# A change to a kernel

A Trainium2 kernel in raw Bass. Each change is traced through the code before it is run; then its result is given, and at the end why.

## The inputs

From the reference program:

~~~python
D_MODEL = 1024
BATCH = 1
SEQ = 256
DEPTH = 1
CHUNK = 64
Q_BLOCK = 128
EPS = 1e-6
MLA_HEADS = 8
QK_NOPE = 64
QK_ROPE = 32
QK_HEAD = QK_NOPE + QK_ROPE
V_HEAD = 64
Q_LORA = 256
KV_LORA = 128
ROPE_THETA = 10000.0
LRU_WIDTH = 1024
LRU_BLOCKS = 8
LRU_BW = LRU_WIDTH // LRU_BLOCKS
CONV_WIDTH = 4
LRU_C = 8.0
PEER_HEADS = 8
N_KEYS = 128
N_EXPERTS = N_KEYS * N_KEYS
PEER_DKEY = 256
PEER_HALF = PEER_DKEY // 2
PEER_TOPK = 16
TOKEN_BLOCK = 128
IN_COLS = Q_LORA + KV_LORA + QK_ROPE + 2 * LRU_WIDTH + 2 * D_MODEL
IN_SPLITS = [Q_LORA, Q_LORA + KV_LORA, Q_LORA + KV_LORA + QK_ROPE,
             Q_LORA + KV_LORA + QK_ROPE + LRU_WIDTH,
             Q_LORA + KV_LORA + QK_ROPE + 2 * LRU_WIDTH]
N_HEADS_ATTN = 8
HEAD_DIM = 64
ATTN_WIDTH = N_HEADS_ATTN * HEAD_DIM
MOBA_BLOCK = 256
MOBA_TOPK = 3
Q_CHUNK = 32
ROPE_THETA_2 = 500000.0
ROT_DIM = HEAD_DIM // 4
CONV_WIDTH_2 = 512
CONV_K = 3
N_BRANCH = 2
N_GROUPS = 4
EXPERTS_PER_GROUP = 8
TOPK_IN_GROUP = 2
N_MOD = 6
def setup_inputs(seed=0):
    out = dict(first_inputs(seed))
    for name, value in second_inputs(seed + 1).items():
        if name != "x":
            out[name + "_2"] = value
    return out
def setup_inputs(seed=0):
    import zlib
    import numpy as np
    out = dict(_drawn_inputs(seed))
    spreads = {}
    factors = {'norm1_g': 6.223,
     'q_a_norm_g': 8.0,
     'kv_a_norm_g': 8.0,
     'q_norm_g': 8.0,
     'k_norm_g': 8.0,
     'conv_b': 4.096,
     'b_rg': 8.0,
     'b_ig': 7.972,
     'norm2_g': 15.865,
     'g_norm1_2': 5.715,
     'g_norm2_2': 28.944,
     'g_q_2': 64.0,
     'g_k_2': 64.0,
     'conv_b_2': 64.0,
     'b_rg_2': 64.0,
     'b_re_2': 64.0}
    for name, (base, spread) in spreads.items():
        noise = np.random.default_rng([zlib.crc32(name.encode()), seed]).standard_normal(out[name].shape)
        drawn = base * np.exp(spread * noise) if base else spread * noise
        out[name] = __import__('jax').numpy.asarray(drawn.astype(out[name].dtype))
    for name, factor in factors.items():
        out[name] = (out[name] * factor).astype(out[name].dtype)
    return out
~~~

## The kernel

This version passes the check below. Parts that the changes do not touch are left out, as marked.

~~~python
import math
from contextlib import ExitStack
import numpy as np
import concourse.bass as bass
from concourse import mybir
from concourse.alu_op_type import AluOpType as ALU
F32 = mybir.dt.float32
I32 = mybir.dt.int32
U32 = mybir.dt.uint32
ACT = mybir.ActivationFunctionType
AX = mybir.AxisListType
P = 128
T = 256
TT = T // P
D = 1024
DC = D // P
# ... lines 17 to 23 left out
PH = 8
NKEY = 128
TOPK = 16
NEXP = 32
# ... lines 28 to 30 left out
OVER = 16
NSLOT = 6
SLAB = 4096
NROW = 8
NPAIR = TT * PH
# ... lines 36 to 88 left out
def constants():
# ... lines 90 to 92 left out
    parts.append(("ident", (p == j)))
    parts.append(("ones", np.ones((P, P))))
    parts.append(("before", (p < j)))
# ... lines 96 to 98 left out
    parts.append(("bound1", np.concatenate([chunked, full, chunked], 1)))
    parts.append(("bound2", np.concatenate([causal, full, causal], 1)))
    parts.append(("slot4", np.broadcast_to(np.arange(P) % SLOTS, (P, P))))
# ... lines 102 to 104 left out
    parts.append(("fold", fold))
    parts.append(("iota32", np.broadcast_to(np.arange(32), (P, 32))))
    freq1 = (1.0 / (np.float32(10000.0) ** (np.arange(0, ROT1, 2, dtype=np.float32) / np.float32(ROT1)))).astype(np.float32)
    parts.append(("freq", np.broadcast_to(freq1, (P, 16))))
    freq2 = (np.float32(500000.0) ** (-np.arange(0, ROT2, 2, dtype=np.float32) / np.float32(ROT2))).astype(np.float32)
    ang = (np.arange(T, dtype=np.float32)[:, None] * freq2[None, :]).astype(np.float32).reshape(TT, P, 8).transpose(1, 0, 2)
    parts.append(("cos2", np.cos(ang.astype(np.float64)).reshape(P, 16)))
    parts.append(("sin2", np.sin(ang.astype(np.float64)).reshape(P, 16)))
# ... lines 113 to 116 left out
    return where, np.ascontiguousarray(np.concatenate([np.asarray(a, np.float32) for _, a in parts], 1))
def attention_plan(tag, fill):
    out = [(f"{tag}qT{i}", "A" if i % 2 else "D", []) for i in range(8)]
    out.append((f"{tag}S0", "D", []))
    for h in range(HEADS):
        if h + 1 < HEADS:
            out.append((f"{tag}S{h + 1}", "D", []))
        if h < HEADS - 1:
            out += fill.get(h, [])
        if h == 4:
            out.append((f"{tag}O0", "D", []))
        out.append((f"{tag}PT{h}", "A", []))
        if h == 5:
            out.append((f"{tag}AT0", "A", []))
# ... lines 131 to 133 left out
def first_fill():
    fill = {h: [(f"mg{4 + h}", "A", [f"in_mg{2 + h // 2}"] if h % 2 else [])] for h in range(4)}
    for i, h in enumerate((4, 5, 6, 7)):
# ... lines 137 to 143 left out
def make_plan():
    pl = [("ss1", "D", []), ("cq", "D", []), ("ckr", "D", ["in_small"]), ("lx0", "D", []), ("sscq", "D", [])]
# ... lines 146 to 155 left out
    pl += [("pq0", "A", []), ("ht0", "A", []), ("ht1", "A", []), ("sc0", "A", []), ("ht2", "A", []), ("ht3", "A", [])]
    for h in range(1, PH):
        pl += [(f"pq{h}", "A", [f"w_query{h // 2}"] if h % 2 else []), (f"sc{h}", "A", ["keys"] if h == PH - 1 else [])]
# ... lines 159 to 170 left out
    pl += [("rt0", "D", []), ("rt1", "D", [])] + [(f"hu{i}", "A", []) for i in range(4)]
    pl += [("pos", "D", []), ("cnt", "D", [])]
    return pl
def bank_plan(plan):
    banks, turn = [], 0
    tail = {"rt0": 4, "rt1": 5, "hu0": 0, "hu1": 1, "hu2": 2, "hu3": 3, "pos": 7, "cnt": 6}
    for name, _, _ in plan:
        if name in tail:
            banks.append(tail[name])
        elif name[:2] in ("ht", "acc"[:2]) and name[-1] in "0123" and name[:-1] in ("ht", "acc"):
            banks.append(int(name[-1]))
        elif name[:2] in ("pq", "sc") and name[2:].isdigit():
            banks.append(4 + turn % 4)
            turn += 1
        else:
            banks.append(len(banks) % 8)
    before, last = [], {}
    for n, b in enumerate(banks):
        before.append(last.get(b))
        last[b] = n
# ... lines 191 to 195 left out
def program(nc, g, out, ctx):
# ... lines 197 to 199 left out
    NCST = max(b for _, b in CST.values())
    def sb(name, shape, dt=F32):
        return ctx.enter_context(nc.sbuf_tensor(name, shape, dt))
    def sem(name):
        return ctx.enter_context(nc.semaphore(name))
    slabs = sb("weight_slabs", [P, NSLOT, SLAB])
    rows = sb("gathered_rows", [P, 4, 2 * D])
    xT = sb("xT", [P, DC, T])
    hT = sb("hT", [P, DC, T])
    cols = sb("columns", [P, NCOL])
    rowv = sb("row_vectors", [P, NROWV])
    cst = sb("constants_sb", [P, NCST])
    mod = sb("modulation", [P, 2, 48])
    amul = sb("amul", [P, 4, DC])
    crow = sb("silu_c_rows", [P, D])
# ... lines 215 to 222 left out
    zero = sb("zero", [P, P])[:, :]
    posf = sb("positions_f32", [P, TT])
    work = sb("work", [P, 10324])
    def view(at, n, pat=None, **kw):
        a = work[:, at:at + n]
        return a.rearrange(pat, **kw) if pat else a
    rows_flat = rows[:, :, :].rearrange("p a b -> p (a b)")
    def slot_view(q):
        return slabs[:, q, :] if q < NSLOT else rows_flat[:, 4096 * (NSLOT + 1 - q):4096 * (NSLOT + 2 - q)]
    def C(name, n=None):
        a, b = COL[name]
        return cols[:, a:b] if n is None else cols[:, a + n:a + n + 1]
    def K(name):
        a, b = CST[name]
        return cst[:, a:b]
# ... lines 238 to 241 left out
    ps = [ctx.enter_context(nc.psum_tensor(f"bank{i}", [P, 512], F32)) for i in range(8)]
    PLAN = make_plan()
    INDEX = {name: n for n, (name, _, _) in enumerate(PLAN)}
    BANK, BEFORE = bank_plan(PLAN)
    def evacs(engine, last_index):
        return sum(1 for _, e, _ in PLAN[:last_index + 1] if e == engine)
    chunk_ready = sem("chunk_ready")
    emptied = {"A": sem("chunk_emptied_by_scalar"), "D": sem("chunk_emptied_by_vector")}
    def bank(name):
        return ps[BANK[INDEX[name]]]
    def wait_emptied(eng, name):
        n = INDEX[name]
        e = PLAN[n][1]
        eng.wait_ge(emptied[e], evacs(e, n))
    NORMS = {n: i + 1 for i, n in enumerate(("n1", "lora", "aqk", "n2", "n3", "bqk", "n4"))}
    def cols_of(w, a, b):
        return w[:, a:b].rearrange("(c p) n -> p c n", p=P)
    def slab3(c, n):
        return lambda s: s[:, 0:c * n].rearrange("p (c n) -> p c n", n=n)
    SL = slabs_layout()
    slot_of = {}
    for n, entry in enumerate(SL):
        slot_of[entry[0]] = n % NSLOT
# ... lines 265 to 267 left out
    late = late[late.index("in2_0"):]
    for n, name in enumerate(late):
        slot_of[name] = cycle[n % NSLOT]
    MOE_SLOT = [cycle[(len(late) + q) % NSLOT] for q in range(6)]
    SL += [("moe2_w1", SLAB)] + [(f"moe{e}_{w}", SLAB) for e in range(2) for w in ("w1", "w3", "w2")] + [("moe2_w3", SLAB)]
    A0 = QC + KVC + KRC
    for q in range(6):
        slot_of[f"moe{q // 3}_{('w1', 'w3', 'w2')[q % 3]}"] = MOE_SLOT[q]
    slot_of["moe2_w1"], slot_of["moe2_w3"] = NSLOT, NSLOT + 1
    SLAB_AT = {name: n for n, (name, _) in enumerate(SL)}
    SLOT = [slot_of[name] for name, _ in SL]
    slab_before, last_in = [], {}
    for n, (name, _) in enumerate(SL):
        slab_before.append(last_in.get(SLOT[n]))
        last_in[SLOT[n]] = name
    slab_done = {s: n for n, (_, _, done) in enumerate(PLAN) for s in done}
    loads_of_slot, slab_value = [0] * (NSLOT + 2), []
    for n in range(len(SL)):
# ... lines 286 to 297 stand in the diff
    act_step = sem("act_step")
    zero_ready = sem("zero_ready")
    silu_ready, square_ready = sem("silu_ready"), sem("square_ready")
    var_ready, std_ready = sem("var_ready"), sem("std_ready")
    scaled_ready, h_ready = sem("scaled_ready"), sem("h_ready")
    trig_arg, trig_done = sem("trig_arg"), sem("trig_done")
    lora_sq, lora_ready = sem("lora_squares"), sem("lora_ready")
    lam_exp = sem("lambda_exp")
    lru_const = sem("lru_constants")
    conv_ready = sem("conv_ready")
    gate_val = sem("gate_value")
    decay_ready, decay_sq = sem("decay_ready"), sem("one_minus_a2")
    input_scale = sem("input_scale")
    lru_root = sem("lru_root")
    rec_ready = sem("rec_ready")
    qk_in, qk_square, qk_ready = sem("qk_in"), sem("qk_square"), sem("qk_ready")
    bias_ready, exp_ready = sem("max_ready"), sem("exp_ready")
    y_ready, x_ready, x_part = sem("y_ready"), sem("x_ready"), sem("x_part_ready")
    stored = sem("stored")
# ... lines 317 to 319 left out
    row_in = [sem(f"row{k}_gathered") for k in range(NROW)]
    row_free = [sem(f"row{k}_free") for k in range(NROW)]
# ... lines 322 to 326 left out
    m_pwt, m_w2, m_comb = sem("moe_place_turned"), sem("moe_w2_done"), sem("moe_combined")
    pick_ready, x4_out, xt_out = sem("moe_pick_ready"), sem("moe_x4_out"), sem("moe_xt_out")
    hp_out, silu_out, hid_ready = sem("moe_hp_out"), sem("moe_silu_out"), sem("moe_hidden_ready")
    place_ready, placeT_out = sem("moe_place_ready"), sem("moe_placeT_out")
    y0_out, y1_out = sem("moe_y0_out"), sem("moe_y1_out")
# ... lines 332 to 337 left out
    cq = rows_flat[:, 6400:6912].rearrange("p (c t) -> p c t", c=2)
# ... lines 339 to 365 left out
    sc = view(0, 4096, "p (h n) -> p h n", h=PH)
# ... lines 367 to 370 left out
    hot = view(6400, 512, "p (s k j) -> p s k j", s=2, k=TOPK)
    carrier = view(9188, 1)
    stage = view(6912, 256)
    diag = view(7168, NROW * P, "p (k n) -> p k n", k=NROW)
# ... lines 375 to 382 left out
    eidx = view(8192, NPAIR * TOPK, "p (b n) -> p b n", b=NPAIR).bitcast(I32)
    gsoft = view(8448, NPAIR * TOPK, "p (b n) -> p b n", b=NPAIR)
    gsum = view(8704, 2 * NPAIR, "p (b n) -> p b n", b=NPAIR)
# ... lines 386 to 388 left out
    row_at = [rows[:, k, :] for k in range(4)]
    row_at += [slabs[:, 4 + k // 2, (k % 2) * 2 * D:(k % 2 + 1) * 2 * D] for k in range(4)]
# ... lines 391 to 404 left out
    oh = view(6736, 512, "p (o e) -> p o e", o=OVER)
    oh2 = view(7248, 512, "p (o e) -> p o e", o=OVER)
    oact = view(7760, 16)
    keyb = view(7776, 100, "p (t n) -> p t n", t=TT)
    wb = view(7876, 100, "p (t n) -> p t n", t=TT)
    etabf = view(7976, 52)
    etab = view(8028, 52).bitcast(I32)
    npair_sb = etab[:, 50:51]
    oshift = view(8080, 16)
    gexp4 = view(8096, 8, "p (t n) -> p t n", t=TT)
    cntv = view(8104, 32)
    pick = view(8192, 128, "p (b t s) -> p b t s", b=2, t=TT)
    x4s = view(2816, 512)
    xts = view(3328, 512, "p (b c a s) -> p b c a s", b=2, c=4, a=2)
    hps = view(8320, 512)
    sil = view(8832, 128, "p (c s) -> p c s", c=4)
    hts = view(8960, 128, "p (c s) -> p c s", c=4)
    place = view(2560, 256, "p (t n) -> p t n", t=TT)
# ... lines 423 to 428 stand in the diff
    def _(sp):
        sp.dma_start(crow[:, :], g["c_row"].partition_broadcast(P)).then_inc(c_in, 16)
        for n, (name, words) in enumerate(SL):
            if slab_before[n] in slab_done:
                sp.wait_ge(chunk_ready, slab_done[slab_before[n]] + 1)
            if slab_before[n] in DOTTED:
                sp.wait_ge(dots_done, DOTTED.index(slab_before[n]) + 1)
            if name == "ada1":
                sp.dma_start(xT[:, :, :], g["xT"]).then_inc(x_in, 16)
                sp.dma_start(cst[:, :], g["constants"]).then_inc(consts_in, 16)
                sp.dma_start(cols[:, :], g["columns"]).then_inc(consts_in, 16)
            if name == "in_lx0":
                sp.dma_start(posn[:, :], g["pos"]).then_inc(extras_in, 16)
                sp.dma_start(rowv[:, :], g["rows"].partition_broadcast(P)).then_inc(extras_in, 16)
                sp.dma_start(wroute[:, :, :], g["w_route"]).then_inc(extras_in, 16)
            if name == "bda0":
                sp.wait_ge(dots_done, DOTTED.index("ada11") + 1)
                sp.dma_start(crow[:, :], g["c_row_2"].partition_broadcast(P)).then_inc(c_in, 16)
            if name == "in2_0":
                for k in range(NROW):
                    sp.wait_ge(row_in[k], 16 * NPAIR * TOPK // NROW)
            if name in late[4:6]:
                sp.wait_ge(chunk_ready, INDEX["acc3"] + 1)
            if name == "moe2_w1":
                sp.wait_ge(chunk_ready, INDEX["bS7"] + 1)
            if name == "moe2_w3":
                sp.wait_ge(chunk_ready, INDEX["xp3"] + 1)
            if name.startswith("moe"):
                src = g[f"{name[5:]}_moe"][int(name[3])]
            else:
                src = g["slabs"][n, :, 0:words]
            sp.dma_start(slot_view(SLOT[n])[:, 0:words], src).then_inc(slab_loaded[SLOT[n]], 16)
# ... lines 461 to 483 stand in the diff
            for par in range(2):
                e = sp.value_load(etab[0:1, bass.ds(i * 2 + par, 1)], min_val=0, max_val=NEXP - 1)
                for w in range(3):
                    slot = BLOCK_SLOTS[4 + par][w]
                    sp.wait_ge(m_w2 if w == 2 else m_w13, (i * 2 + par - 1) * (2 if w == 2 else 1))
# ... lines 489 to 497 stand in the diff
            n = INDEX[name]
            if BEFORE[n] is not None:
                wait_emptied(pe, PLAN[BEFORE[n]][0])
            return ps[BANK[n]]
        def slab(name):
            n = SLAB_AT[name]
            pe.wait_ge(slab_loaded[SLOT[n]], slab_value[n])
# ... lines 505 to 510 stand in the diff
                for k in range(nk):
                    if fresh is not None and t == 0:
                        pe.wait_ge(h_ready, DC * fresh + k + 1)
                    last = nc.tensor.matmul(b[:, t * T:(t + 1) * T], w[:, k, f0 + t * P:f0 + (t + 1) * P],
                                            rhs(k) if callable(rhs) else rhs[:, k, :], start=(k == 0), stop=(k == nk - 1))
            done(last)
        def turn4(name, src, ready=None):
            b = begin(name)
            if ready:
                pe.wait_ge(*ready)
            for q in range(4):
                last = nc.tensor.transpose(b[:, q * P:(q + 1) * P], src(q), ident)
            done(last)
        def sum_squares(name, n):
            b = begin(name)
            for k in range(DC):
                if k % 2 == 0:
                    pe.wait_ge(square_ready, 4 * n + k // 2 + 1)
                last = nc.tensor.matmul(b[:, 0:T], ones, sqx[:, k, :], start=(k == 0), stop=(k == DC - 1))
            done(last)
        def attention(tag, hd, nth, fill):
            for i in range(8):
# ... lines 533 to 538 left out
                done(last)
            def scores(h):
# ... lines 541 to 543 left out
                done(nc.tensor.matmul(b[:, P:P + T], q[:, P:T], k, start=True, stop=True))
            wait_emptied(pe, f"{tag}qT6")
            wait_emptied(pe, f"{tag}qT7")
            def weighted(grp):
# ... lines 548 to 557 left out
                done(last)
# ... lines 559 to 562 left out
            for h in range(HEADS):
                if h + 1 < HEADS:
                    scores(h + 1)
                if h < HEADS - 1:
                    fill(h)
                if h == 4:
                    weighted(0)
                b = begin(f"{tag}PT{h}")
                pe.wait_ge(exp_ready, 2 * (HEADS * nth + h + 1))
                for q in range(3):
                    last = nc.tensor.transpose(b[:, q * P:(q + 1) * P], pb[:, h % 2, q * P:(q + 1) * P], ident)
                done(last)
                if h == 5:
                    turn_heads(0)
            fill(HEADS - 1)
            weighted(1)
            fill(HEADS)
            turn_heads(1)
            fill(HEADS + 1)
            wait_emptied(pe, f"{tag}AT1")
# ... lines 583 to 588 stand in the diff
            nc.tensor.matmul(b[:, 0:T], w[:, k, QC:QC + KVC], hT[:, k, :], start=(k == 0), stop=(k == DC - 1))
        for t in range(TT):
            for k in range(DC):
                last = nc.tensor.matmul(b[:, T + t * KRC:T + (t + 1) * KRC], hT[:, k, t * P:(t + 1) * P],
                                        w[:, k, QC + KVC:A0], start=(k == 0), stop=(k == DC - 1))
        done(last)
        feature_pair("lx0", slab3(8, 512)(slab("in_lx0")), 0, hT, DC)
        b = begin("sscq")
        pe.wait_ge(lora_sq, 1)
        nc.tensor.matmul(b[:, 0:T], ones, lsq[:, 0, :], start=True, stop=False)
        nc.tensor.matmul(b[:, 0:T], ones, lsq[:, 1, :], start=False, stop=True)
        done(nc.tensor.matmul(b[:, T:2 * T], ones, lsq[:, 2, :], start=True, stop=True))
        for i in range(1, 4):
            feature_pair(f"lx{i}", slab3(8, 512)(slab(f"in_lx{i // 2}")), T * (i % 2), hT, DC)
        pe.wait_ge(lora_ready, 1)
        s = slab("qkv")
        wq = slab3(2, 768)(s)
        for t in range(TT):
            for i in range(2):
                b = begin(f"qp{t}{i}")
                for k in range(2):
                    last = nc.tensor.matmul(b[:, 0:384], cq[:, k, t * P:(t + 1) * P], wq[:, k, i * 384:(i + 1) * 384],
                                            start=(k == 0), stop=(k == 1))
                done(last)
        for t in range(TT):
            for i in range(2):
                b = begin(f"kv{t}{i}")
                done(nc.tensor.matmul(b[:, :], ckv[:, t * P:(t + 1) * P], s[:, 1536 + i * 512:2048 + i * 512],
                                      start=True, stop=True))
        s = slab("gates")
        for c in range(DC):
# ... lines 620 to 624 left out
            done(last)
        for i in range(4):
            feature_pair(f"lg{i}", slab3(8, 512)(slab(f"in_lg{i // 2}")), T * (i % 2), hT, DC)
        for i in range(4):
            feature_pair(f"mg{i}", slab3(8, 512)(slab(f"in_mg{i // 2}")), T * (i % 2), hT, DC)
        def beside(h):
            if h < 4:
                feature_pair(f"mg{4 + h}", slab3(8, 512)(slab(f"in_mg{2 + h // 2}")), T * (h % 2), hT, DC)
            elif h < HEADS:
                pe.wait_ge(rec_ready, 1)
                feature_pair(f"yl{h - 4}", slab3(8, 512)(slab(f"o_lru{(h - 4) // 2}")), T * (h % 2), gate, DC)
        attention("a", HD1, 0, beside)
        w = slab3(4, 1024)(slab("o_attn"))
# ... lines 638 to 640 left out
        for i in range(4):
            feature_pair(f"xo{i}", slab3(8, 512)(slab(f"w_out{i // 2}")), T * (i % 2), lambda k: yT[k // 2][:, k % 2, :], DC)
        sum_squares("ss2", 1)
        def query(h, a=0, z=2 * DC):
            w = slab3(8, 512)(slab(f"w_query{h // 2}"))
            b = begin(f"pq{h}") if a == 0 else bank(f"pq{h}")
            for q in range(a, z):
                p, k = divmod(q, DC)
                f0 = T * (h % 2) + p * P
                if h == 0 and p == 0:
                    pe.wait_ge(h_ready, DC + k + 1)
                last = nc.tensor.matmul(b[:, p * T:(p + 1) * T], w[:, k, f0:f0 + P], hT[:, k, :], start=(k == 0), stop=(k == DC - 1))
            if z == 2 * DC:
                done(last)
        def key_scores(h):
            keys = slab3(16, P)(slab("keys"))
            wait_emptied(pe, f"pq{h}")
            b = begin(f"sc{h}")
            for t in range(TT):
                for p in range(2):
                    q = 2 * t + p
# ... lines 662 to 667 stand in the diff
            turn4(f"ht{i}", lambda q: hT[:, 4 * half + q, t * P:(t + 1) * P])
        turn_tokens(0)
        turn_tokens(1)
        key_scores(0)
        turn_tokens(2)
        turn_tokens(3)
        query(1)
        key_scores(1)
        pe.wait_ge(zero_ready, 1)
# ... lines 677 to 703 stand in the diff
            b = begin(name)
            for k in range(DC):
                if fresh is not None:
# ... lines 707 to 712 stand in the diff
        for n, kind in enumerate(("zx", "zb")):
            for i in range(2):
                feature_pair(f"{kind}{i}", slab3(8, 512)(slab(f"in2_{3 + n}")), T * i, hT, DC)
        def beside(h):
            if h < 2:
                feature_pair(f"zc{h}", slab3(8, 512)(slab("in2_5")), T * h, hT, DC)
            else:
                feature_pair(f"zg{h - 2}", slab3(8, 512)(slab(f"in2_{6 + (h - 2) // 2}")), T * (h % 2), hT, DC)
        attention("b", HD2, 1, beside)
        w = slab3(4, 1024)(slab("w_pa"))
        for i in range(4):
            feature_pair(f"wa{i}", w, T * i, attT, 4)
        pe.wait_ge(rec_ready, 2)
        w = slab3(4, 1024)(slab("w_pb"))
        for i in range(4):
            feature_pair(f"wb{i}", w, T * i, zb, 4)
        pe.wait_ge(y_ready, 2)
# ... lines 730 to 735 stand in the diff
            for t in range(TT):
                last = nc.tensor.matmul(rt[t][:, 0:NROUTE], hT[:, k, t * P:(t + 1) * P], wroute[:, k, :], start=(k == 0), stop=(k == DC - 1))
                if k == DC - 1:
                    done(last)
# ... lines 740 to 748 stand in the diff
        nc.tensor.matmul(b[:, 0:32], before, assign[:, 0, :], start=True, stop=True)
        nc.tensor.matmul(b[:, 32:64], before, assign[:, 1, :], start=True, stop=False)
        done(nc.tensor.matmul(b[:, 32:64], ones, assign[:, 0, :], start=False, stop=True))
        b = begin("cnt")
        nc.tensor.matmul(b[:, 0:32], ones, assign[:, 0, :], start=True, stop=False)
        done(nc.tensor.matmul(b[:, 0:32], ones, assign[:, 1, :], start=False, stop=True))
        A, B, Cb, Db = ps[4], ps[5], ps[6], ps[7]
        fold = K("fold")
        def pick_tokens(par):
            for half in range(2):
                for t in range(TT):
                    j = 2 * half + t
                    last = nc.tensor.matmul(B[32 * j:32 * j + 32, :], pick[:, par, t, :], htok[:, t, half * 512:(half + 1) * 512],
                                            start=True, stop=True, tile_position=(0, 32 * j))
            last.then_inc(m_x4, 1)
        def fold_x():
            for c in range(4):
                last = nc.tensor.matmul(Db[:, T + 64 * c:T + 64 * c + 64], x4s[:, c * P:(c + 1) * P], fold, start=True, stop=True)
            last.then_inc(m_xt, 1)
        def combine(par):
# ... lines 769 to 775 stand in the diff
        wait_emptied(pe, "pos")
        fold_x()
        wait_emptied(pe, "cnt")
        def expert_block(n1, par, slots, values, first=False):
            s1, s3, s2 = slots
            v1, v3, v2 = values
            ws = [slab3(8, 512)(slot_view(s1)), slab3(8, 512)(slot_view(s3))]
            pe.wait_ge(xt_out, n1)
            pe.wait_ge(y0_out, n1)
            pe.wait_ge(slab_loaded[s1], v1)
            pe.wait_ge(slab_loaded[s3], v3)
            for q in range(4):
                for j in range(4):
                    kc = 2 * q + j % 2
                    last = nc.tensor.matmul(A[32 * j:32 * j + 32, :], xts[:, par, kc % 4, kc // 4, :], ws[j // 2][:, kc, :],
                                            start=(q == 0), stop=(q == 3), tile_position=(0, 32 * j))
            last.then_inc(m_w13, 1)
# ... lines 793 to 799 stand in the diff
            pe.wait_ge(hid_ready, n1)
            for c in range(4):
                last = nc.tensor.matmul(Cb[:, 64 * c:64 * c + 64], hps[:, c * P:(c + 1) * P], fold, start=True, stop=True)
            last.then_inc(m_fold, 1)
            pe.wait_ge(place_ready, n1)
            for t in range(TT):
                last = nc.tensor.transpose(Db[:, t * P:(t + 1) * P], place[:, t, :], ident)
            last.then_inc(m_pwt, 1)
            pe.wait_ge(x4_out, n1 + 1)
# ... lines 809 to 818 stand in the diff
            expert_block(b + 1, b % 2, BLOCK_SLOTS[b], block_value[b], first=b == 0)
        pe.wait_ge(table_ready, 1)
        npair = pe.value_load(npair_sb[0:1, :], min_val=NEXP // 2, max_val=(NEXP + OVER) // 2)
        with pe.Fori(2, npair) as i:
# ... lines 823 to 835 stand in the diff
        def take(name):
            act.wait_ge(chunk_ready, INDEX[name] + 1)
            return bank(name)
        def freed(ins):
            ins.then_inc(emptied["A"], 1)
        steps = [0]
        def link(ins):
            steps[0] += 1
            ins.then_inc(act_step, 1)
            act.wait_ge(act_step, steps[0])
        def root(n, width):
            act.wait_ge(var_ready, n)
            A(std[:, 0:width], var[:, 0:width], ACT.Sqrt).then_inc(std_ready, 1)
        def modulated(n):
            shift = mod[:, n // 2, 24 * (n % 2):24 * (n % 2) + DC]
            for c in range(DC):
                act.wait_ge(scaled_ready, DC * n + c + 1)
                A(hT[:, c, :], hT[:, c, :], ACT.Identity, bias=shift[:, c:c + 1]).then_inc(h_ready, 1)
# ... lines 854 to 864 left out
        def attention_rest(tag, hd, nth, fill):
# ... lines 866 to 871 left out
            def soft_head(h):
                act.wait_ge(bias_ready, HEADS * nth + h + 1)
                for t, (a, z) in enumerate(((0, P), (P, 3 * P))):
# ... lines 875 to 893 left out
        A(crow[:, :], crow[:, :], ACT.Silu).then_inc(silu_ready, 1)
# ... lines 895 to 931 left out
        A(crow[:, :], crow[:, :], ACT.Silu).then_inc(silu_ready, 1)
# ... lines 933 to 935 left out
        def query_out(h):
            if h >= 2:
                act.wait_ge(chunk_ready, INDEX[f"sc{h - 2}"] + 1)
# ... lines 939 to 954 left out
        for m in range(NPAIR):
            act.wait_ge(gate_ready, m + 1)
            for r in range(TOPK):
                n = m * TOPK + r
                k, col = r % NROW, n % 32
                j, h = n % (2 * TOPK), m // 2 + 2
                if h < PH and j == 2 * DC + 2:
                    query_out(h)
                if h < PH and j == 2 * DC + 6:
# ... lines 964 to 967 left out
                if n >= NROW:
                    act.wait_ge(row_free[k], n // NROW)
                A(diag[:, k, :], ident, ACT.Copy, scale=wexp[:, col:col + 1]).then_inc(diag_ready, 1)
            if m + 2 < NPAIR:
# ... lines 972 to 991 left out
        for i in range(4):
            freed(A(htok[:, i // 2, (i % 2) * 512:(i % 2 + 1) * 512], take(f"hu{i}")[:, :], ACT.Copy))
# ... lines 994 to 998 left out
        A(xts[:, 0, :, :, :], ps[7][:, T:2 * T].rearrange("p (c a s) -> p c a s", c=4, a=2), ACT.Copy).then_inc(xt_out, 1)
        def expert_block(n1, par):
            act.wait_ge(m_w13, n1)
            A(hps[:, :], ps[4][:, :], ACT.Copy).then_inc(hp_out, 1)
            act.wait_ge(m_fold, n1)
            act.wait_ge(hid_ready, n1)
            A(sil[:, :, :], ps[6][:, 0:T].rearrange("p (c a s) -> p c a s", c=4, a=2)[:, :, 0, :], ACT.Silu)\
                .then_inc(silu_out, 1)
            act.wait_ge(m_xt, n1 + 1)
            A(xts[:, 1 - par, :, :, :], ps[7][:, T:2 * T].rearrange("p (c a s) -> p c a s", c=4, a=2), ACT.Copy)\
                .then_inc(xt_out, 1)
            A(placeT[:, par, :], ps[7][:, 0:T], ACT.Copy).then_inc(placeT_out, 1)
            act.wait_ge(m_w2, n1 * 2 - 1)
            A(y4s[:, par, 0:512], ps[4][:, :], ACT.Copy).then_inc(y0_out, 1)
# ... lines 1013 to 1015 left out
        npair = act.value_load(npair_sb[0:1, :], min_val=NEXP // 2, max_val=(NEXP + OVER) // 2)
        with act.Fori(2, npair) as i:
# ... lines 1018 to 1020 left out
    def _(pool):
        for m in range(NPAIR):
            pool.wait_ge(index_ready, m + 1)
            for r in range(TOPK):
                n = m * TOPK + r
                k = r % NROW
                if n == 4:
                    pool.wait_ge(chunk_ready, INDEX["pq1"] + 1)
                if n >= NROW:
                    pool.wait_ge(row_free[k], n // NROW)
                nc.gpsimd.indirect_dma_start(
                    out=row_at[k], out_offset=None, in_=g["expert_uv"],
                    in_offset=bass.IndirectOffsetOnAxis(ap=eidx[:, m, r:r + 1], axis=0)).then_inc(row_in[k], 16)
    @block.vector
    def _(dve):
# ... lines 1036 to 1041 left out
        def take(name):
            dve.wait_ge(chunk_ready, INDEX[name] + 1)
            return bank(name)
        def freed(name, ins):
            ins.then_inc(emptied["D"], 1)
            dve.wait_ge(emptied["D"], evacs("D", INDEX[name]))
# ... lines 1048 to 1062 left out
        def scaled(n):
            for c in range(DC):
                V.scalar_tensor_tensor(out=hT[:, c, :], in0=xT[:, c, :], scalar=amul[:, n, c:c + 1], in1=rst[:, 0:T],
# ... lines 1066 to 1071 left out
        def slab_dots(name):
            n = SLAB_AT[name]
            b, at = (0, 4 * int(name[3:])) if name[0] == "a" else (1, 4 * int(name[3:]))
            dve.wait_ge(silu_ready, 1 + b)
            dve.wait_ge(slab_loaded[SLOT[n]], slab_value[n])
            for q in range(4):
                w = slabs[:, SLOT[n], q * D:(q + 1) * D]
                ins = V.tensor_tensor_reduce(out=w, in0=w, in1=crow[:, :], scale=1.0, scalar=0.0, op0=ALU.mult, op1=ALU.add,
                                             accum_out=mod[:, b, at + q:at + q + 1])
            ins.then_inc(dots_done, 1)
            dve.wait_ge(dots_done, DOTTED.index(name) + 1)
# ... lines 1083 to 1095 left out
        def qk_norm(tag, hd, nth, t, r0, half, cos, sin, gq, gk):
# ... lines 1097 to 1100 left out
            t1, t2 = qk[:, :, r0:r0 + half], qk[:, :, r0 + half:r0 + 2 * half]
            cb = cos.unsqueeze(1).to_broadcast([P, 16, half])
            sb_ = sin.unsqueeze(1).to_broadcast([P, 16, half])
            rt = [r[:, 0:16 * half].rearrange("p (h d) -> p h d", h=16) for r in rot]
# ... lines 1105 to 1149 left out
        def residual(name, b, i):
            bk = take(f"{name}{i}")
            for q in range(2):
                c = 2 * i + q
                ins = V.scalar_tensor_tensor(out=xT[:, c, :], in0=bk[:, q * T:(q + 1) * T], scalar=mod[:, b, 16 + c:17 + c],
# ... lines 1155 to 1157 left out
        V.memset(zero, 0.0).then_inc(zero_ready, 1)
# ... lines 1159 to 1211 left out
        freed("cq", V.tensor_copy(cq[:, :, :], pair(take("cq"))))
# ... lines 1213 to 1215 left out
        link(V.tensor_tensor(lsq[:, 0:2, :], cq[:, :, :], cq[:, :, :], ALU.mult))
# ... lines 1217 to 1236 left out
        for k in range(2):
            V.scalar_tensor_tensor(out=cq[:, k, :], in0=cq[:, k, :], scalar=C("q_a_norm_g", k), in1=rst[:, 0:T],
# ... lines 1239 to 1252 left out
        def recurrence_gate(c):
            dve.wait_ge(emptied["A"], evacs("A", INDEX[f"lr{c}"]))
# ... lines 1255 to 1298 left out
        def route(m, part):
            n = [0 if part == 0 else 7]
            def then(ins, plain=False):
# ... lines 1302 to 1304 left out
                if plain:
                    V.tensor_copy(carrier, zero[:, 0:1])
            def top16(lists):
                for half in range(2):
                    a, z = 8 * half, 8 * half + 8
# ... lines 1310 to 1312 left out
                    then(ins, plain=half == 0)
                    if half == 0:
# ... lines 1315 to 1325 left out
            then(V.tensor_tensor(cand.rearrange("p (a b) -> p a b", a=TOPK),
                                 stop_[:, 0, :].unsqueeze(2).to_broadcast([P, TOPK, TOPK]),
                                 stop_[:, 1, :].unsqueeze(1).to_broadcast([P, TOPK, TOPK]), ALU.add), plain=True)
            assert n[0] == 7, n[0]
        def second_half(m, then, top16):
            top16([(best, bpos, cand)])
            V.tensor_tensor(gsoft[:, m, :], best, best[:, 0:1].to_broadcast([P, TOPK]), ALU.subtract).then_inc(best_ready, 1)
# ... lines 1333 to 1335 left out
            for q in range(2):
                ins = V.tensor_tensor(hot[:, q, :, :], bhalff[:, q, :].unsqueeze(2).to_broadcast([P, TOPK, TOPK]),
                                      K("iota32")[:, 0:TOPK].unsqueeze(1).to_broadcast([P, TOPK, TOPK]), ALU.is_equal)
            then(ins)
            for q in range(2):
                ins = V.tensor_tensor(hot[:, q, :, :], hot[:, q, :, :], itopf[:, q, :].unsqueeze(1).to_broadcast([P, TOPK, TOPK]), ALU.mult)
# ... lines 1342 to 1350 left out
        def row_dot(m, r):
            n = m * TOPK + r
            k, col = r % NROW, n % 32
            dve.wait_ge(row_in[k], (n // NROW + 1) * 16)
            V.tensor_tensor_reduce(out=row_at[k][:, 0:D], in0=row_at[k][:, 0:D], in1=htok[:, m % 2, :], scale=1.0, scalar=0.0,
# ... lines 1356 to 1364 left out
        for m in range(NPAIR):
            for r in range(TOPK):
                if r == 4 and m + 2 < NPAIR:
# ... lines 1368 to 1370 left out
                if r == 12 and m + 2 < NPAIR:
                    route(m + 2, 1)
                row_dot(m, r)
            if 0 < m < NPAIR - 1:
# ... lines 1375 to 1432 left out
        for s in (y0_out, y1_out, placeT_out, hid_ready, m_pwt):
# ... lines 1434 to 1472 left out
        V.tensor_copy(x4s, ps[5][:, :]).then_inc(x4_out, 1)
# ... lines 1474 to 1509 left out
        def expert_block(n1, par, here, ahead):
# ... lines 1511 to 1513 left out
            ins.then_inc(place_ready, 1)
            dve.wait_ge(m_x4, n1 + 1)
            V.tensor_copy(x4s, ps[5][:, :]).then_inc(x4_out, 1)
            dve.wait_ge(silu_out, n1)
            V.tensor_tensor(hts[:, :, :], sil[:, :, :], ps[6][:, 0:T].rearrange("p (c a s) -> p c a s", c=4, a=2)[:, :, 1, :], ALU.mult)\
                .then_inc(hid_ready, 1)
            pick_of(par, ahead)
            dve.wait_ge(m_w2, n1 * 2)
            V.tensor_copy(y4s[:, par, 512:D], ps[5][:, :]).then_inc(y1_out, 1)
        expert_block(1, 0, slice(0, 1), slice(2, 3))
        overflow_experts()
        expert_block(2, 1, slice(1, 2), slice(3, 4))
        overflow_table()
        overflow_keys(0)
        expert_block(3, 0, slice(2, 3), slice(4, 5))
        overflow_keys(1)
        V.nop().then_inc(table_ready, 1)
        expert_block(4, 1, slice(3, 4), slice(5, 6))
        npair = dve.value_load(npair_sb[0:1, :], min_val=NEXP // 2, max_val=(NEXP + OVER) // 2)
# ... lines 1533 to 1543 stand in the diff
    a = {k: np.asarray(v) for k, v in inputs.items()}
    def per_partition(v):
        return v.reshape(-1, P).T
    COL, NCOL = columns_layout()
    columns = np.zeros((P, NCOL), np.float32)
    for name, (lo, hi) in COL.items():
        v = a[name].reshape(-1)
        columns[:, lo:hi] = per_partition(v)
    ROW, NROWV = rows_layout()
    rowv = np.zeros((NROWV,), np.float32)
    for name, (lo, hi) in ROW.items():
        rowv[lo:hi] = -BIG if name == "gap" else a[name].reshape(-1)
    arrays = {
        "xT": a["x"][0].T.reshape(DC, P, T).transpose(1, 0, 2),
        "columns": columns,
        "rows": rowv,
        "constants": constants()[1],
        "pos": a["positions"][0].reshape(TT, P).T,
        "w_route": np.concatenate([a["w_rg_2"][0], np.zeros((D, 4), np.float32), a["w_re_2"][0]], axis=1).reshape(DC, P, NROUTE).transpose(1, 0, 2),
# ... lines 1563 to 1567 left out
    for n, (name, words) in enumerate(layout):
        arrays["slabs"][n, :, 0:words] = slab_of(a, name)
    for name in ("w1", "w3", "w2"):
# ... lines 1571 to 1581 left out
~~~

## The check

Each version is built for the chip and then run in the instruction-level simulator with its race detector on. The run must end, and the outputs must be finite and agree with the reference within bounds. A version can fail by a data race, a semaphore race, a deadlock, NaN or inf, wrong values, a read of memory that it has not written, or a refusal by the build. The simulator fills memory that was never written with NaN and refuses most reads of bytes that still belong to an earlier tile. The race detector takes semaphore waits and drains, with what follows from them, as order. Queue order serves between TensorE's matmuls and transposes, except in the row-tile case below; on another engine it does not order a compute instruction's write after an earlier compute instruction's read, whatever the distance. It also counts as data races, when nothing orders them, two engines on one PSUM bank and 32-partition quadrant, reads included; two matmuls from different row tiles of one tiling mode into one bank and quadrant; and two Pool instructions in which different Q7 cores both read or both write the same 16 partitions, the cores being counted from each operand's start partition. A wait on an engine's compute instruction covers its earlier compute instructions. Most reads of SBUF or PSUM bytes last written under another tensor's name are refused, padding included.

## Change 1, to the kernel above

~~~diff
--- before.py
+++ after.py
@@ -286,12 +286,13 @@
         loads_of_slot[SLOT[n]] += 16
         slab_value.append(loads_of_slot[SLOT[n]])
     m0, m1, m2, m3, m4, m5 = MOE_SLOT
-    BLOCK_SLOTS = [(m0, m1, m2), (m3, m4, m5), (NSLOT, NSLOT + 1, m0), (m1, m2, m3), (m4, m5, m0), (m1, m2, m3)]
-    block_value = [[slab_value[SLAB_AT[f"moe{b}_{w}"]] if b < 2 or (b == 2 and w != "w2") else loads_of_slot[BLOCK_SLOTS[b][q]] + 16
-                    for q, w in enumerate(("w1", "w3", "w2"))] for b in range(4)]
-    pair_base = [max(block_value[b][q] for b in range(4) for q in range(3) if BLOCK_SLOTS[b][q] == m) for m in range(NSLOT)]
+    BLOCK_SLOTS = [(m0, m1, m2), (m3, m4, m5), (NSLOT, NSLOT + 1, NSLOT + 2), (m0, m1, m2), (m3, m4, m5), (m0, m1, m2)]
+    block_value = [[slab_value[SLAB_AT[f"moe{b}_{w}"]] for w in ("w1", "w3", "w2")] for b in range(2)]
+    block_value.append([16, 16, 48])
+    block_value.append([loads_of_slot[m] + 16 for m in (m0, m1, m2)])
+    pair_base = [loads_of_slot[m] + (16 if m in (m0, m1, m2) else 0) for m in range(NSLOT)]
     DOTTED = [f"ada{i}" for i in range(12)] + [f"bda{i}" for i in range(12)]
-    slab_loaded = [sem(f"slab{i}_loaded") for i in range(NSLOT + 2)]
+    slab_loaded = [sem(f"slab{i}_loaded") for i in range(NSLOT + 3)]
     x_in, consts_in, extras_in = sem("x_in"), sem("consts_in"), sem("extras_in")
     c_in, dots_done = sem("c_row_in"), sem("slab_dots_done")
     dve_step = sem("dve_step")
@@ -423,6 +424,11 @@
     placeT = view(2048, 512, "p (b n) -> p b n", b=2)
     y4s = view(0, 2048, "p (b n) -> p b n", b=2)
     outT = hT[:, :, :]
+    hT_flat = hT[:, :, :].rearrange("p c t -> p (c t)")
+    def w2_part(slot, j):
+        if slot < NSLOT + 2:
+            return slot_view(slot)[:, j * D:(j + 1) * D]
+        return (hT_flat[:, 0:D], hT_flat[:, D:2 * D], crow[:, :], view(9088, D))[j]
     ROUTE = 18
     block = ctx.enter_context(nc.Block())
     @block.sync
@@ -461,23 +467,25 @@
         def load(b, w, slot):
             name = ("w1_moe", "w3_moe", "w2_moe")[w]
             sp.dma_start(slabs[:, slot, :], g[name][b]).then_inc(slab_loaded[slot], 16)
+        sp.wait_ge(chunk_ready, INDEX["hu3"] + 1)
+        sp.dma_start(hT_flat, g["w2_moe"][2][:, 0:2 * D]).then_inc(slab_loaded[NSLOT + 2], 16)
+        sp.dma_start(w2_part(NSLOT + 2, 2), g["w2_moe"][2][:, 2 * D:3 * D]).then_inc(slab_loaded[NSLOT + 2], 16)
+        sp.dma_start(w2_part(NSLOT + 2, 3), g["w2_moe"][2][:, 3 * D:4 * D]).then_inc(slab_loaded[NSLOT + 2], 16)
         sp.wait_ge(m_w13, 1)
-        load(2, 2, m0)
-        load(3, 0, m1)
+        load(3, 0, m0)
+        load(3, 1, m1)
         sp.wait_ge(m_w2, 2)
-        load(3, 1, m2)
+        load(3, 2, m2)
         sp.wait_ge(m_w13, 2)
-        load(3, 2, m3)
-        load(4, 0, m4)
+        load(4, 0, m3)
+        load(4, 1, m4)
         sp.wait_ge(m_w2, 4)
-        load(4, 1, m5)
-        sp.wait_ge(m_w2, 6)
-        load(4, 2, m0)
+        load(4, 2, m5)
         sp.wait_ge(m_w13, 4)
-        load(5, 0, m1)
-        load(5, 1, m2)
+        load(5, 0, m0)
+        load(5, 1, m1)
         sp.wait_ge(m_w2, 8)
-        load(5, 2, m3)
+        load(5, 2, m2)
         sp.wait_ge(table_ready, 1)
         npair = sp.value_load(npair_sb[0:1, :], min_val=NEXP // 2, max_val=(NEXP + OVER) // 2)
         with sp.Fori(3, npair) as i:
@@ -489,9 +497,10 @@
                     name = ("w1_moe", "w3_moe", "w2_moe")[w]
                     src = g[name][bass.ds(e, 1)].rearrange("o p n -> p (o n)")
                     sp.dma_start(slabs[:, slot, :], src).then_inc(slab_loaded[slot], 16)
-        sp.wait_ge(x_ready, 1)
-        sp.dma_start(out, outT[:, :, :]).then_inc(stored, 16)
-        sp.wait_ge(stored, 16)
+        for i in range(4):
+            sp.wait_ge(x_ready, i + 1)
+            sp.dma_start(out[:, 2 * i:2 * i + 2, :], outT[:, 2 * i:2 * i + 2, :]).then_inc(stored, 16)
+        sp.wait_ge(stored, 64)
     @block.tensor
     def _(pe):
         def begin(name):
@@ -505,6 +514,12 @@
             return slabs[:, SLOT[n], :]
         def done(ins):
             ins.then_inc(chunk_ready, 1)
+        def keep_running(name, count):
+            n = INDEX[name]
+            if BEFORE[n] is not None:
+                wait_emptied(pe, PLAN[BEFORE[n]][0])
+            for _ in range(count):
+                nc.tensor.matmul(ps[BANK[n]][:, :], zero, cst[:, 0:512], start=True, stop=True)
         def feature_pair(name, w, f0, rhs, nk, fresh=None):
             b = begin(name)
             for t in range(2):
@@ -583,6 +598,8 @@
         pe.wait_ge(consts_in, 32)
         sum_squares("ss1", 0)
         w = slab3(8, A0)(slab("in_small"))
+        pe.wait_ge(dots_done, 3)
+        keep_running("cq", 3)
         feature_pair("cq", w, 0, hT, DC, fresh=0)
         b = begin("ckr")
         for k in range(DC):
@@ -662,6 +679,7 @@
                     last = nc.tensor.matmul(b[:, q * P:(q + 1) * P], qT[:, h % 2, p * T + t * P:p * T + (t + 1) * P],
                                             keys[:, 2 * h + p, :], start=True, stop=True)
             done(last)
+        keep_running("pq0", 4)
         query(0)
         def turn_tokens(i):
             t, half = divmod(i, 2)
@@ -677,27 +695,24 @@
         for i in range(4):
             wait_emptied(pe, f"ht{i}")
             nc.tensor.matmul(ps[i][:, :], zero, cst[:, 0:512], start=True, stop=False)
-        def expert_row(t, k, n):
+        def expert_row(t, k, n, closing=False):
             pe.wait_ge(diag_ready, n)
             for c in range(DC):
                 last = nc.tensor.matmul(ps[c // 2][:, (c % 2) * T + t * P:(c % 2) * T + (t + 1) * P],
-                                        row_at[k][:, D + c * P:D + (c + 1) * P], diag[:, k, :], start=False, stop=False)
-            last.then_inc(row_free[k], 1)
-        for m in range(2 * (PH - 2)):
+                                        row_at[k][:, D + c * P:D + (c + 1) * P], diag[:, k, :], start=False, stop=closing and c % 2 == 1)
+                if closing and c % 2:
+                    done(last)
+            if not closing:
+                last.then_inc(row_free[k], 1)
+        for m in range(NPAIR):
             for r in range(TOPK):
                 n = m * TOPK + r
-                expert_row(m % 2, r % NROW, n + 1)
-                j = n % (2 * TOPK)
-                if j < 2 * DC:
-                    query(m // 2 + 2, j, j + 1)
-                elif j == 2 * DC + 3:
-                    key_scores(m // 2 + 2)
-        with pe.Fori(PH - 2, PH) as i:
-            for t in range(TT):
-                for r in range(TOPK):
-                    expert_row(t, r % NROW, i * (TT * TOPK) + (t * TOPK + r + 1))
-        for i in range(4):
-            done(nc.tensor.matmul(ps[i][:, :], zero, cst[:, 0:512], start=False, stop=True))
+                expert_row(m % 2, r % NROW, n + 1, closing=n == NPAIR * TOPK - 1)
+                h, j = m // 2 + 2, n % (2 * TOPK)
+                if h < PH and j < 2 * DC:
+                    query(h, j, j + 1)
+                elif h < PH and j == 2 * DC + 3:
+                    key_scores(h)
         sum_squares("ss3", 2)
         def token_tile(name, slab_name, t, fresh=None):
             w = slab3(8, 512)(slab(slab_name))
@@ -707,6 +722,7 @@
                     pe.wait_ge(h_ready, DC * fresh + k + 1)
                 last = nc.tensor.matmul(b[:, :], hT[:, k, t * P:(t + 1) * P], w[:, k, :], start=(k == 0), stop=(k == DC - 1))
             done(last)
+        keep_running("zq0", 4)
         for n, kind in enumerate(("zq", "zk", "zv")):
             for t in range(TT):
                 token_tile(f"{kind}{t}", f"in2_{n}", t, fresh=2 if n == 0 and t == 0 else None)
@@ -730,6 +746,7 @@
         for i in range(4):
             feature_pair(f"xp{i}", slab3(8, 512)(slab(f"w_o_2{i // 2}")), T * (i % 2), lambda k: yT[k // 2][:, k % 2, :], DC)
         sum_squares("ss4", 3)
+        keep_running("rt0", 6)
         rt = [begin(f"rt{t}") for t in range(TT)]
         for k in range(DC):
             pe.wait_ge(h_ready, 24 + k + 1)
@@ -740,9 +757,6 @@
         for i in range(4):
             t, half = divmod(i, 2)
             turn4(f"hu{i}", lambda q, t=t, half=half: hT[:, 4 * half + q, t * P:(t + 1) * P])
-        for c in range(4):
-            wait_emptied(pe, f"hu{c}")
-            nc.tensor.matmul(ps[c][:, :], zero, cst[:, 0:512], start=True, stop=False)
         pe.wait_ge(assign_ready, 1)
         b = begin("pos")
         before = K("before")
@@ -769,7 +783,8 @@
             for c in range(DC):
                 last = nc.tensor.matmul(ps[c // 2][:, (c % 2) * T:(c % 2 + 1) * T], y4s[:, par, c * P:(c + 1) * P],
                                         placeT[:, par, :], start=False, stop=False)
-            last.then_inc(m_comb, 1)
+        for c in range(4):
+            wait_emptied(pe, f"hu{c}")
         pe.wait_ge(pick_ready, 1)
         pick_tokens(0)
         pe.wait_ge(x4_out, 1)
@@ -793,7 +808,10 @@
             pe.wait_ge(pick_ready, n1 + 1)
             pe.wait_ge(y1_out, n1)
             pick_tokens(1 - par)
-            if not first:
+            if first:
+                for c in range(4):
+                    nc.tensor.matmul(ps[c][:, :], zero, cst[:, 0:512], start=True, stop=False)
+            else:
                 pe.wait_ge(placeT_out, n1)
                 combine(1 - par)
             pe.wait_ge(hp_out, n1)
@@ -809,10 +827,9 @@
             fold_x()
             pe.wait_ge(hid_ready, n1 + 1)
             pe.wait_ge(slab_loaded[s2], v2)
-            w2 = slab3(4, 1024)(slot_view(s2))
             for half, bk in enumerate((A, B)):
                 for j in range(4):
-                    last = nc.tensor.matmul(bk[32 * j:32 * j + 32, :], hts[:, j, :], w2[:, j, half * 512:(half + 1) * 512],
+                    last = nc.tensor.matmul(bk[32 * j:32 * j + 32, :], hts[:, j, :], w2_part(s2, j)[:, half * 512:(half + 1) * 512],
                                             start=True, stop=True, tile_position=(0, 32 * j))
                 last.then_inc(m_w2, 1)
         for b in range(4):
@@ -823,13 +840,13 @@
             for par in range(2):
                 slots = BLOCK_SLOTS[4 + par]
                 expert_block(i * 2 + (par + 1), par, slots, [i * 16 + (pair_base[q] - 16) for q in slots])
+        pe.wait_ge(placeT_out, npair * 2 + 1)
         pe.wait_ge(y0_out, npair * 2 + 1)
-        pe.wait_ge(y1_out, npair * 2 + 1)
-        pe.wait_ge(placeT_out, npair * 2 + 1)
-        combine(1)
-        for c in range(4):
-            last = nc.tensor.matmul(ps[c][:, :], zero, cst[:, 0:512], start=False, stop=True)
-        last.then_inc(m_comb, 1)
+        for c in range(DC):
+            if c == 4:
+                pe.wait_ge(y1_out, npair * 2 + 1)
+            nc.tensor.matmul(ps[c // 2][:, (c % 2) * T:(c % 2 + 1) * T], y4s[:, 1, c * P:(c + 1) * P], placeT[:, 1, :],
+                             start=False, stop=c % 2 == 1).then_inc(m_comb, 1)
     @block.scalar
     def _(act):
         A = nc.scalar.activation
@@ -1533,11 +1550,12 @@
         with dve.Fori(2, npair) as i:
             for par in range(2):
                 expert_block(i * 2 + (par + 1), par, bass.ds(i * 2 + par, 1), bass.ds(i * 2 + (par + 2), 1))
-        dve.wait_ge(m_comb, npair * 2 + 1)
         for c in range(DC):
+            dve.wait_ge(m_comb, c + 1)
             ins = V.scalar_tensor_tensor(out=outT[:, c, :], in0=ps[c // 2][:, (c % 2) * T:(c % 2 + 1) * T], scalar=mod[:, 1, 40 + c:41 + c],
                                          in1=xT[:, c, :], op0=ALU.mult, op1=ALU.add)
-        ins.then_inc(x_ready, 1)
+            if c % 2:
+                ins.then_inc(x_ready, 1)
 def kernel(**inputs):
     import concourse.bacc as bacc
     from concourse.bass_utils import run_bass_kernel_spmd
~~~

### Trace

1. Hunks in order.
- `BLOCK_SLOTS`, `block_value`, `pair_base`: blocks now rotate over m0..m2 and m3..m5. Block 2's w2 goes to a new slot NSLOT+2, with one more semaphore.
- `w2_part`: NSLOT+2 is hT (2 x 1024 words), crow, and work[9088:10112].
- SP: three DMAs after hu3, reordered loads, and four output stores.
- PE: `keep_running` before cq, pq0, zq0 and rt0.
- PE: the expert row loop is unrolled with a `closing` row, and the old closing matmuls are gone.
- PE: zeroing of banks 0..3 moves into the first expert block. `combine` no longer increments m_comb.
- PE tail: the combine is unrolled, with one m_comb increment per c and no closing zero matmul.
- DVE tail: waits m_comb c+1 for each c, and increments x_ready on odd c.

2. Do slot values match the loads? Write L for `loads_of_slot`.
- Block 3 waits L+16 on m0, m1, m2. SP issues `load(3, 0, m0)` and `load(3, 1, m1)` after m_w13 1, when block 0's w1 and w3 have been read, and m2 after m_w2 2.
- Block 4 is i=2, par=0, and the value is 32 + pair_base - 16. For m3, pair_base is L, giving L+16, which is `load(4, 0, m3)`.
- Block 5 on m0 has pair_base L+16, giving L+32, the second extra load.
- At i=3, par=0 the SP loop waits m_w13 5 and m_w2 10, the end of block 4 (n1=5), before overwriting m3..m5. PE then expects L+32 on m3, which is correct.
- m0's second load comes after m_w13 4, hence after PE's wait for the first. Counts agree.

3. Is block 2's w2 in place? Slots NSLOT and NSLOT+1 each get one load, so 16 and 16. NSLOT+2 gets three DMAs, and only the full 48 is waited for. By the Trainium skill's DMA page, a full count means all data landed, and no intermediate value is used. Parts j=0..3 take source columns j*1024, the same as the old `slab3(4, 1024)`. Each rhs slice is [128, 512]: legal.

4. Who still uses those bytes?
- hT is read last by rt0, rt1 and hu0..hu3 on PE, and SP waits `INDEX["hu3"] + 1`.
- crow's last printed readers are the bda dots. The modulation they produce precedes the n4 norm and so hu3.
- work[9088:10112] begins exactly at the end of hts (8960+128). It contains carrier at 9188, whose printed use is in `route`, which comes before the acc banks and hu3. Lines 375 to 404 and the DVE tail are partly left out, so any other use there cannot be judged.
- outT is hT. DVE writes it after m_comb, which follows on PE the block-2 reads and their wait of 48.

5. `keep_running("cq", 3)` reads `zero`. Is it written? PE waits dots_done 3. DVE's memset is printed at the head of the DVE stream, and the dots helper is called after it as far as printed. cst is covered by consts_in 32. For pq0, zq0 and rt0 the helper waits for the previous tenant to be emptied, and the real group restarts with start=True from the same engine. It increments nothing, so chunk_ready is unaffected.

6. Row loop. n=0 is m=0, t=0, k=0, with diag_ready 1. n=191 is the last with h=7. From m=12, h=8 and no query is made. n=255 has closing True: c=1,3,5,7 stop and call done, four chunk_ready increments in acc0..acc3 order. Bank 0's last write is c=1, so acc0's signal comes after all of bank 0's writes. row_free[7] ends at 31, while the waits ask at most 255//8 = 31. That closes.

7. Zeroing in the first block. The hu emptied waits now stand before `pick_tokens(0)`, so htok is still covered. In block n1=1 the start=True matmuls into banks 0..3 come after those waits. Combine first runs in block 2. The has_written bits are set there before any start=False add.

8. Does anything wait on the m_comb increments that were dropped? The printed ACT block waits m_w13, m_fold, hid_ready, m_xt and m_w2, and y4s and placeT reuse is covered by m_w2 and m_xt following combine in PE order. The only printed waiter is DVE's tail. m_comb therefore counts 1..8 from the tail alone. Lines 1013 to 1015 are left out.

9. The tail itself. PE: `nc.tensor.matmul(ps[c // 2][:, (c % 2) * T:...], ...).then_inc(m_comb, 1)`. DVE: `dve.wait_ge(m_comb, c + 1)` then a read of `ps[c // 2]`.
- c=0: PE writes ps[0][:, 0:256], and m_comb becomes 1. DVE passes and reads ps[0][:, 0:256] on all 128 partitions.
- c=1: PE goes straight on to write ps[0][:, 256:512], all four quadrants, with no wait between c=0 and c=1.

Is there any order from DVE's read of c=0 to PE's c=1? The only PE wait inside the loop is at c=4, on y1_out, incremented earlier by DVE's last expert block, before the c=0 read. Is there an order the other way, c=1's write before the c=0 read? That would need m_comb 2, but the wait is 1. Neither holds.

The columns are disjoint, but the Trainium skill's PSUM page says a TensorE write and a VectorE read on the same bank and quadrant collide even at different addresses, and must be guarded by bank and quadrant. The check counts this as a data race too.

The same pair occurs at c=2 with c=3 in ps[1], c=4 with 5 in ps[2], and c=6 with 7 in ps[3]. The odd reads are fine: c=1's wait of 2 follows both writes of ps[0].

10. Does the store side hold? x_ready goes up on c=1,3,5,7, each covering the even c before it. SP waits i+1 and stores chunks 2i and 2i+1. stored ends at 64. That closes.

11. Weighing. Loads, values and new buffers agree, and no deadlock is seen. One fault is found: the per-c handoff at the tail splits a bank between PE's second write and DVE's first read. The missing order exists on every schedule, and the values would likely be right. The forecast is a data race on PSUM bank 0 between the c=1 matmul and DVE's c=0 read.

Verdict before the run: it fails with a data race (chance of passing: 4 in 100).

### Result

The version failed with a data race.

~~~text
PsumBankConflict: PSUM bank conflict (core 0): DVE READ(bank0) and the earlier PE WRITE(bank0) both use PSUM bank 0, partitions 0-31, and nothing orders them: the earlier instruction is PE instruction #4887 and engine DVE is only synchronized with PE instructions through #4886.
Prior Instruction I-4825 :  PE Matmult out=[dt.float32@bank0_set+256:[[512, 128], [1, 256]]] in=[dt.float32@work_set+2304:[[10324, 128], [1, 256]], dt.float32@work_set+1152:[[10324, 128], [1, 128]]] start_tensor_calc=False stop_tensor_calc=True tile_size=(128, 128) tile_position=(0, 0)  update:S[moe_combined]++1
Current Instruction I-11032 : DVE TensorScalarPtr wait:S[moe_combined]>=1 out=[dt.float32@hT_set:[[2048, 128], [1, 256]]] in=[dt.float32@bank0_set:[[512, 128], [1, 256]], dt.float32@modulation_set+88:[[96, 128], [1, 1]], dt.float32@xT_set:[[2048, 128], [1, 256]]] op0=AluOpType.mult reverse0=False op1=AluOpType.add reverse1=False apply_transpose=False is_tensor_scalar_addr=False is_scalar_tensor_tensor=True is_tensor_tensor_scan=False negate_second_output=False 
~~~

## Trying a fix

Step 9 found this: the earlier instruction, PE #4887, is the `c=1` matmul into bank 0 at +256, and the DVE read waits only `moe_combined>=1`, synchronized through #4886. Both columns' reads must follow the bank's second write, so the wait becomes 2, 4, 6, 8, covering all four banks.

~~~diff
--- before.py
+++ after.py
@@ -1552,5 +1552,5 @@
                 expert_block(i * 2 + (par + 1), par, bass.ds(i * 2 + par, 1), bass.ds(i * 2 + (par + 2), 1))
         for c in range(DC):
-            dve.wait_ge(m_comb, c + 1)
+            dve.wait_ge(m_comb, (c | 1) + 1)
             ins = V.scalar_tensor_tensor(out=outT[:, c, :], in0=ps[c // 2][:, (c % 2) * T:(c % 2 + 1) * T], scalar=mod[:, 1, 40 + c:41 + c],
                                          in1=xT[:, c, :], op0=ALU.mult, op1=ALU.add)
~~~

Each even read now follows both writes of its bank, while PE goes on only into later banks, so no pair shares a bank. The tail makes exactly eight increments and the largest wait is 8, so no new deadlock arises. What remains is a second fault behind the first: the four split stores, the hT reuse, or an unseen waiter on m_comb in left-out lines. The printed orders hold, so a pass is likely. Chance of passing: 90 in 100.

The patched version passed the check.

The pass confirms that DVE's waits of 2, 4, 6 and 8 put both reads of each bank after its second write; it was not run on a chip. The patch cures the fault and gives up only the overlap of an even `c` read with the next matmul into the same bank; the handoff per bank stays. PE's increments on even `c` now release no read by themselves; signalling on odd `c` alone, with DVE's waits renumbered 1 to 4, would serve too. The try says that both columns' reads must follow the bank's second write. For the even read that is one way of two: it could also come before that write, if PE waited for the read. The `keep_running` calls and the moved zeroing passed only together with the rest.

## Why change 1 failed

The rule that decides it is the one step 9 takes from the PSUM skill page and the check: accesses are judged by bank and 32-partition quadrant, not by column.

Before the change, the tail was protected by one DVE wait on `npair * 2 + 1`, reached only after the last matmul into all four banks.

On a chip, the page records `PSUM_COLLISION`, status 1004 and wrong read data when such accesses overlap. Whether these two overlap there was not run.

The trace in hindsight. Step 9 decided it and found the reported pair, with the same gap at c=2, 4 and 6. Recounting agrees: `row_free[7]` ends at 31, block 4 waits L+16 on m3, block 5 waits L+32 on m0, and `stored` ends at 64.

One claim is unsupported as to the chip. Step 11 says "the values would likely be right", but the PSUM page says that readers whose accesses collide mostly get wrong data; the runs give no output values of the failing version to judge by.

Steps 4, 5 and 8 rested partly on left-out lines: other users of work[9088:10112], the order of the dots call after the memset, and ACT's lines after `y0_out`. The patched version's pass settles these doubts for the check, since the patch leaves those places alone.

To carry over. When one semaphore wait at the end is split into per-piece handoffs of PSUM, check that each read is ordered against every TensorE write to the same bank and quadrant, not merely to the columns being read: either the signal follows the last such write, or TensorE waits for the read before it writes there again.
